# A change to a kernel

A Trainium2 kernel in raw Bass. Each change is traced through the code before it is run; then its result is given, and at the end why.

## The inputs

From the reference program:

~~~python
D_MODEL = 1024
BATCH = 1
SEQ = 1024
DEPTH = 1
DEC_BATCH = 8
DEC_SEQ = 8
PAST_LEN = 8192
PAGE_SIZE = 128
HEAD_DIM = 64
N_RET_HEADS = 8
N_ATT_HEADS = 8
RET_WIDTH = N_RET_HEADS * HEAD_DIM
ATT_WIDTH = N_ATT_HEADS * HEAD_DIM
MIX_WIDTH = RET_WIDTH + ATT_WIDTH
W_IN_COLS = 4 * RET_WIDTH + 3 * ATT_WIDTH
RET_CHUNK = 128
DIL_PATTERNS = ((128, 1), (512, 4), (2048, 16))
MAX_WINDOW = 2048
ATT_BLOCK = 128
N_BUCKETS = 32
MAX_DISTANCE = 2048
ROPE_BASE = 10000.0
D_FF = -(-8 * D_MODEL // (3 * 256)) * 256
NORM_EPS = 1e-6
GN_EPS = 1e-5
kernel_name = 'hymba_retention_dilated_swa_decoder_step'
_drawn_inputs = setup_inputs
def setup_inputs(seed: int = 0) -> dict:
    key = jax.random.key(seed)
    ks = jax.random.split(key, 20)
    f32 = jnp.float32
    L = min(MAX_WINDOW, PAST_LEN)
    nrm = lambda k, shape, s: jax.random.normal(k, shape, f32) * s
    gain = lambda k, shape: 1.0 + 0.05 * jax.random.normal(k, shape, f32)
    return {
        'x_prompt': nrm(ks[0], (BATCH, SEQ, D_MODEL), 1.0),
        'x_sample': nrm(ks[1], (DEC_BATCH, DEC_SEQ, D_MODEL), 1.0),
        'state_ret': nrm(ks[2], (DEPTH, DEC_BATCH, N_RET_HEADS, HEAD_DIM, HEAD_DIM), 1.0),
        'cache_k_win': nrm(ks[3], (DEPTH, DEC_BATCH, L, N_ATT_HEADS, HEAD_DIM), 1.0),
        'cache_v_win': nrm(ks[4], (DEPTH, DEC_BATCH, L, N_ATT_HEADS, HEAD_DIM), 1.0),
        'rel_bias': nrm(ks[5], (N_BUCKETS, N_ATT_HEADS), 0.5),
        'w_in': nrm(ks[6], (DEPTH, D_MODEL, W_IN_COLS), D_MODEL ** -0.5),
        'g_ret': gain(ks[7], (DEPTH, N_RET_HEADS, HEAD_DIM)),
        'w_out': nrm(ks[8], (DEPTH, MIX_WIDTH, D_MODEL), MIX_WIDTH ** -0.5),
        'g_pre_mix': gain(ks[9], (DEPTH, D_MODEL)),
        'g_post_mix': gain(ks[10], (DEPTH, D_MODEL)),
        'g_pre_ffn': gain(ks[11], (DEPTH, D_MODEL)),
        'g_post_ffn': gain(ks[12], (DEPTH, D_MODEL)),
        'w_gu': nrm(ks[13], (DEPTH, D_MODEL, 2 * D_FF), D_MODEL ** -0.5),
        'w_down': nrm(ks[14], (DEPTH, D_FF, D_MODEL), D_FF ** -0.5),
    }
def setup_inputs(seed=0):
    import zlib
    import numpy as np
    out = dict(_drawn_inputs(seed))
    spreads = {}
    factors = {}
    for name, (base, spread) in spreads.items():
        noise = np.random.default_rng([zlib.crc32(name.encode()), seed]).standard_normal(out[name].shape)
        drawn = base * np.exp(spread * noise) if base else spread * noise
        out[name] = __import__('jax').numpy.asarray(drawn.astype(out[name].dtype))
    for name, factor in factors.items():
        out[name] = (out[name] * factor).astype(out[name].dtype)
    return out
~~~

## The kernel

This version passes the check below. Parts that the changes do not touch are left out, as marked.

~~~python
import numpy as np
from contextlib import ExitStack
import concourse.bass as bass
from concourse import mybir
F32 = mybir.dt.float32
F32R = mybir.dt.float32r
ALU = mybir.AluOpType
ACT = mybir.ActivationFunctionType
AXX = mybir.AxisListType.X
D_MODEL, SEQ, DEC_B, DEC_T, PAST = 1024, 1024, 8, 8, 8192
HD, NH, NPAIR = 64, 8, 4
WID = NH * HD
ZC = 7 * WID
L = 2048
D_FF = 2816
NS = DEC_B * DEC_T
NTOK = SEQ + NS
KT = D_MODEL // 128
PT = SEQ // 128
TT = PT + 1
EPS, GN_EPS = 1e-6, 1e-5
NEG = -1e30
N_BUCKETS, MAX_DISTANCE = 32, 2048
WIDE, REST, STILES = 8, 1536, 11
TABW = 1152
# ... lines 26 to 83 left out
def copy_windows(eng, A, kept, row, n):
    flat = lambda name: A[name][0].rearrange("b l h d -> b (l h d)")
    for new, old in (("ks_sample", "cache_k_win"), ("vs_sample", "cache_v_win")):
        eng.dma_start(flat(new)[:, bass.ds(row * WID, n * WID)],
                      flat(old)[:, bass.ds(row * WID + DEC_T * WID, n * WID)]).then_inc(kept, 16)
# ... lines 89 to 96 left out
TAB_ROWS = 128
ORDER = (2, 0, 1, 3, 4, 5, 6)
ROTATED, GATED, SCALED = (1, 2), 3, 4
RING_Z = 4
class RetentionInputs:
    NAMES = (("gain_q", "c_gain_q"), ("gain_k", "c_gain_k"), ("mask", "c_mask"), ("mask_s", "c_mask_s"),
             ("final", "c_final"), ("last_s", "c_last_s"), ("chunk_s", "c_chunk_s"), ("bmask", "c_bmask"))
    def __init__(self, nc, ctx, A):
        sb = lambda n, s: ctx.enter_context(nc.sbuf_tensor(n, s, F32))
        self.A, self.base = A, nc.sbuf_base
        self.zr = [sb(f"zr{t}", [128, 4, NH, HD]) for t in range(2)]
        self.rope = sb("rope", [128, TT, 2, HD])
        self.tabs = {n: sb(n, A[c].shape) for n, c in self.NAMES}
        self.g_row = sb("g_row", [128, WID])
        self.landed = [nc.alloc_semaphore(f"zr_landed{t}") for t in range(TT)]
        self.tab_landed = nc.alloc_semaphore("tab_landed")
# ... lines 113 to 116 left out
            eng.dma_start(self.tabs[n][:], self.A[name]).then_inc(self.tab_landed, 16)
        eng.dma_start(self.g_row[:, :], self.A["g_ret"][0].rearrange("h d -> (h d)").partition_broadcast(128)).then_inc(self.tab_landed, 16)
# ... lines 119 to 125 stand in the diff
    x_v = [A["x_prompt"][0, t * 128:(t + 1) * 128, :] for t in range(PT)]
    x_v.append(A["x_sample"].rearrange("b t d -> (b t) d"))
    at = lambda k, t: TT * k + t
    pooled = lambda k: k in ROTATED or k == GATED
    high_at = lambda t: slice(t * 128, t * 128 + 128) if t < PT else slice(SEQ + NS, SEQ + 2 * NS)
    low_at = lambda t: slice(t * 128, t * 128 + 128) if t < PT else slice(SEQ, SEQ + NS)
    with ExitStack() as ctx:
        sb = lambda n, s, d=F32: ctx.enter_context(nc.sbuf_tensor(n, s, d))
        ps = lambda n, s: ctx.enter_context(nc.psum_tensor(n, s, F32))
        sem = lambda n: nc.alloc_semaphore("p1_" + n)
        w_raw = sb("w_raw", [128, 2, HK, WID])
        w_hi, w_lo = sb("w_hi", [128, 2, KT, WID], F32R), sb("w_lo", [128, 2, KT, WID], F32R)
        xt = [ret.zr[i][:, 0:2].rearrange("p a h d -> p (a h d)") for i in range(2)]
        squares = [ret.zr[i][:, 2:4].rearrange("p a h d -> p (a h d)") for i in range(2)]
# ... lines 140 to 145 left out
        z_out = sb("z_out", [128, RING_Z, WID])
        sums = sb("sums", [128, WID])
        part, turned_part = sb("part", [128, 2, NH, HD]), sb("turned_part", [128, 2, NH, HD])
        t_ps = [ps(f"t_ps{i}", [128, HK, 128]) for i in range(2)]
        z_ps = [ps(f"z_ps{i}", [128, WID]) for i in range(3)]
        row_ps = ps("row_ps", [128, 3, 512])
        x_landed = [sem(f"x_landed{i}") for i in range(2)]
        w_landed = [sem(f"w_landed{i}") for i in range(2)]
        g_landed, i_landed, g_turned, g_ready = map(sem, ("g_landed", "i_landed", "g_turned", "g_ready"))
        half_set, squared, mean_ready, rstd_ready, share_ready = map(
            sem, ("half_set", "squared", "mean_ready", "rstd_ready", "share_ready"))
# ... lines 157 to 166 stand in the diff
            if n >= RING_Z:
                eng.wait_ge(z_stored[n % RING_Z], 16 * (n // RING_Z))
            return z_out[:, n % RING_Z, :]
        with nc.Block() as block:
            @block.sync
            def _(sp):
                def load_half(k, q):
                    if k > 0:
                        sp.wait_ge(w_lo_ready, 2 * k + q - 1)
                    sp.dma_start(w_raw[:, q], w_v[q][:, :, ORDER[k] * WID:ORDER[k] * WID + WID]).then_inc(w_landed[q], 16)
# ... lines 177 to 179 left out
                def store_z(k, t):
# ... lines 181 to 185 left out
                    sp.dma_start(z[t * 128:t * 128 + n, ORDER[k] * WID:ORDER[k] * WID + WID],
                                 z_out[128 - n:128, at(k, t) % RING_Z, :]).then_inc(z_stored[at(k, t) % RING_Z], 16)
                sp.dma_start(ident[:, :], A["c_ident"]).then_inc(i_landed, 16)
# ... lines 189 to 193 left out
                sp.wait_ge(one_set, 1)
                sp.dma_start(rel[0:N_BUCKETS, :], A["rel_bias"]).then_inc(rel_landed, 16)
                sp.dma_start(dist[:, :], A["c_dist_p"]).then_inc(rel_landed, 16)
# ... lines 197 to 207 left out
                sp.wait_ge(row_ready, 3)
                sp.dma_start(tab_row, row[:, :]).then_inc(row_stored, 16)
                for k in range(1, GROUPS):
                    if k + 1 < GROUPS:
                        load_weights(k + 1)
                    if k == GROUPS - 2:
                        for m in range(RING_Z):
                            sp.wait_ge(z_stored[m], 16 * 4 * TT // RING_Z)
                        ret.load(sp, z, 0)
                        ret.load(sp, z, 1)
                    for t in range(TT):
                        store_z(k, t)
                        if k < 5 and t in (3, 7):
# ... lines 221 to 229 stand in the diff
                pool.memset(mhalf[:, :], -0.5).then_inc(half_set, 1)
                pool.memset(rel[:, :], 1.0).then_inc(one_set, 1)
# ... lines 232 to 235 left out
                def finish(k, t):
                    n, m = at(k, t), at(k - 1, t)
                    pool.wait_ge(z_evac, n + 1)
                    if k in ROTATED:
# ... lines 240 to 242 left out
                        gain = ret.tabs[("gain_q", "gain_k")[k - 1]]
# ... lines 244 to 246 left out
                    else:
                        pool.tensor_tensor(out_slot(pool, k, t), part[:, n % 2].rearrange("p h d -> p (h d)"),
                                           ret.g_row[:, :], ALU.mult).then_inc(pool_out, 1)
# ... lines 250 to 258 left out
                pool.wait_ge(ret.tab_landed, ret.TABS)
# ... lines 260 to 464 left out
class DistanceTables:
    K, KEYS = N_BUCKETS + 1, STILES * 128
    rows = staticmethod(lambda g: 66 if g == 2 else 99)
    def __init__(self, nc, ctx, A, tab, bias_p, bias_s):
        sb = lambda n, s, d=F32: ctx.enter_context(nc.sbuf_tensor(n, s, d))
        sem = lambda n: nc.alloc_semaphore("p0_" + n)
        self.A, self.tab, self.bias_p, self.bias_s = A, tab, bias_p, bias_s
# ... lines 472 to 476 left out
        (self.landed, self.samples_landed, self.ones_set, self.rel_t_ready, self.bias_done, self.bias_ready,
         self.bias_landed) = map(
            sem, ("landed", "samples_landed", "ones_set", "rel_t_ready", "bias_done", "bias_ready", "bias_landed"))
    def load(self, sp):
        sp.wait_ge(self.ones_set, 1)
        for n in range(3):
            sp.dma_start(self.rel[n * self.K:n * self.K + N_BUCKETS, :], self.A["rel_bias"]).then_inc(self.landed, 16)
        sp.dma_start(self.whose[:, :], self.A["c_whose"]).then_inc(self.landed, 16)
        sp.dma_start(self.dist_s[:, :, :], self.A["c_dist_s"]).then_inc(self.samples_landed, 16)
    def load_bias(self, eng):
        for h in range(NH):
            eng.dma_start(self.bias_p[:, h, :], bass.AP(tensor=self.tab.tensor, offset=h * TAB_ROWS * TABW + 127,
                                                        ap=[[TABW - 1, 128], [1, SEQ]])).then_inc(self.bias_landed, 16)
    def finish(self, sp):
        sp.wait_ge(self.bias_landed, 16 * NH)
    def clear(self, dve):
# ... lines 493 to 504 left out
    def build_samples(self, eng, copy, n, bank):
        eng.wait_ge(self.bias_done, n + 1)
        w = min(512, self.KEYS - 512 * n)
        copy(self.bias_s[:, 512 * n:512 * n + w], bank[:, 0:w]).then_inc(self.bias_ready, 1)
    def sample_products(self, pe, n, bank):
# ... lines 510 to 513 left out
        for g in range(3):
            k = self.rows(g)
# ... lines 516 to 522 stand in the diff
        sem = lambda n: nc.alloc_semaphore("p2_" + n)
        ret.zr += [sb(f"zr{t}", [128, 4, NH, HD]) for t in range(2, TT)]
        zr, landed = ret.zr, ret.landed
        mask, mask_s, final, last_s, chunk_s, bmask = (
            ret.tabs[n] for n in ("mask", "mask_s", "final", "last_s", "chunk_s", "bmask"))
        qT, kT = sb("qT2", [128, 2, NPAIR, 128]), sb("kT2", [128, 2, NPAIR, 128])
        inT = sb("inT", [128, 2, NPAIR, 128])
        S = sb("S", [128, 2, NPAIR, 128])
        kd = sb("kd", [NS, NH, HD])
        oc, sq = sb("oc", [128, 2, NH, HD]), sb("sq", [128, NH, HD])
        stat, mhalf = sb("stat2", [128, TT, 5, NH]), sb("mhalf2", [128, NH])
        mixr, S_out, S_last = kept_on
# ... lines 535 to 541 left out
        (state_landed, qk_turned, qkT_ready, inner_done, inT_ready, update_done, S_ready, last_ready, o_done, sum_ready,
         mean_ready, oc_ready, sq_ready, square_sum_ready, var_ready, rstd_ready, on_ready, mix_ready, cleared, qd_ready,
         kd_ready, vm_ready) = map(
            sem, ("state_landed", "qk_turned", "qkT_ready", "inner_done", "inT_ready", "update_done", "S_ready", "last_ready",
# ... lines 546 to 556 left out
        def one_sequence(eng, b):
            shape = [NS, b.stop - b.start, WID]
            eng.wait_ge(landed[SAMPLE], 16)
            eng.tensor_tensor(vm[:, b, :], head(SAMPLE, 2, 0, NH).unsqueeze(1).broadcast_to(shape),
                              spread(bmask[:, b], shape), ALU.mult).then_inc(vm_ready, 1)
        with nc.Block() as block:
            @block.sync
            def _(sp):
                def store(t):
                    rows = tile_rows(t)
                    sp.wait_ge(mix_ready, t + 1)
# ... lines 568 to 573 stand in the diff
                    sp.dma_start(S_in[HD * par:HD * par + HD, :, :, HD * par:HD * par + HD],
# ... lines 575 to 580 stand in the diff
                ahead(sp)
                sp.wait_ge(last_ready, 2)
                for par in range(2):
                    sp.dma_start(state_p.rearrange("(p r) d e -> r d p e", r=2)[par],
# ... lines 585 to 588 left out
            def _(pool):
                pool.memset(mhalf[:, :], -0.5).then_inc(cleared, 1)
                pool.memset(S[:, :, :, :], 0.0).then_inc(cleared, 1)
# ... lines 592 to 730 left out
            def _(pe):
# ... lines 732 to 806 left out
                keep_awake(pe, o_ps[0][:, :, :], ident[:, :], head(2, 0, 0, NH), 2)
def load_pair(eng, z, q_n, k_n, qk_landed, p):
    rows = z[0:SEQ, :].rearrange("(t p) c -> p t c", p=128)
    for n, dst in enumerate((q_n, k_n)):
        eng.dma_start(dst[:, :, :], rows[:, :, bass.ds((4 + n) * WID + p * 128, 128)]).then_inc(qk_landed, 16)
class Region:
    def __init__(self, nc, lo, hi):
        self.nc, self.next, self.hi = nc, lo, hi
    def __call__(self, name, shape, dtype=F32):
        here = self.next
# ... lines 817 to 823 stand in the diff
    parts = lambda g: 1 if tile(g) < 4 else 2
    def turn_at(g, r, i):
# ... lines 826 to 832 left out
    dve_count = lambda n: n + 1 - (n + 1) // RING
    with ExitStack() as ctx:
# ... lines 835 to 841 stand in the diff
        P_T = sb("P_T", [128, 2, 2, PT, 256])
        least, total, share = (sb(n, [128, UNITS, 2]) for n in ("least", "total", "share"))
        ones = spare("ones", [128, HD])
        S_ps = [ps(f"S_ps{r}", [128, SEQ]) for r in range(2)]
        T_ps = [ps(f"T_ps{i}", [128, 4, 128]) for i in range(RING)]
# ... lines 847 to 855 stand in the diff
                rows = z[0:SEQ, :].rearrange("(t p) c -> p t c", p=128)
                def load_values(p):
                    if p >= 2:
                        sp.wait_ge(V_done, 4 * (p - 1))
                    sp.dma_start(v_n[:, p % 2], rows[:, :, 6 * WID + p * 128:6 * WID + p * 128 + 128]).then_inc(v_landed[p % 2], 16)
                load_values(0)
                load_values(1)
                sp.wait_ge(sout_ready, 2 * NPAIR)
                for par in range(2):
                    sp.dma_start(state_s.rearrange("b (p r) d e -> r d b p e", r=2)[par],
                                 S_out[HD * par:HD * par + HD]).then_inc(retained[2], 16)
                ahead(sp)
                for p in range(NPAIR):
                    if p + 1 < NPAIR:
                        sp.wait_ge(T_done, prep_at(p, 3) + 1)
                        load_pair(sp, z, q_n, k_n, qk_landed, p + 1)
                    if 1 <= p < NPAIR - 1:
                        load_values(p + 1)
# ... lines 874 to 881 stand in the diff
            def _(pool):
                pool.memset(ones[:, :], 1.0).then_inc(ones_set, 1)
                clear(pool)
                for g in range(UNITS):
                    pool.wait_ge(share_ready, g + 1)
                    if g >= 2:
                        pool.wait_ge(V_done, g // 2)
                    for r in range(2):
                        pool.tensor_scalar(diag[:, g % 2, r], ident[:, :], share[:, g, r:r + 1], None,
                                           ALU.mult).then_inc(diag_ready, 1)
                    if g % 3 == 2 and 8 <= g < 29:
                        copy_windows(pool, A, kept, (g // 3 + 11) * SHARE, SHARE)
            @block.scalar
            def _(act):
# ... lines 896 to 900 left out
                def evacuate(g):
                    for r in range(2):
                        for i in range(parts(g)):
                            if on_act(turn_at(g, r, i)):
                                n, top = turn_at(g, r, i), min(tile(g) + 1 - 4 * i, 4)
                                act.wait_ge(T_done, n + 1)
                                if g >= 4:
                                    act.wait_ge(V_done, g // 2 - 1)
# ... lines 909 to 919 left out
                def replicate(b):
                    act.wait_ge(V_done, b + 1)
                    if b:
                        act.wait_ge(O_ready, b)
                    act.copy(rep[:, :], O_ps[:, 1, :]).then_inc(rep_ready, 1)
# ... lines 925 to 939 left out
            def _(dve):
# ... lines 941 to 947 left out
                def evacuate(g):
                    for r in range(2):
                        for i in range(parts(g)):
                            if not on_act(turn_at(g, r, i)):
                                n, top = turn_at(g, r, i), min(tile(g) + 1 - 4 * i, 4)
                                dve.wait_ge(T_done, n + 1)
                                if g >= 4:
                                    dve.wait_ge(V_done, g // 2 - 1)
# ... lines 956 to 966 left out
                def normalise(b):
                    p = b // 4
# ... lines 969 to 975 stand in the diff
                    dve.reciprocal(share[:, g], total[:, g]).then_inc(share_ready, 1)
                prepare(0)
# ... lines 978 to 991 left out
            def _(pe):
# ... lines 993 to 997 left out
                def prepare(p):
                    pe.wait_ge(qk_landed, 32 * p + 32)
# ... lines 1000 to 1027 left out
                def values(b):
# ... lines 1029 to 1033 left out
                    pe.wait_ge(diag_ready, 4 * b + 4)
                    if b:
                        pe.wait_ge(O_ready, b)
# ... lines 1037 to 1045 left out
                    mm.then_inc(V_done, 1)
# ... lines 1047 to 1058 left out
                keep_awake(pe, T_ps[0][:, :, :], ident[:, :], v_n[:, 0, 0:4, :], 4)
def load_keys(eng, A, z, K, landed, b):
    rows, par = window(A["cache_k_win"], b), b % 2
    eng.dma_start(K[:, par, 0:WIDE, :].rearrange("p j c -> p (j c)"), wide(rows, 0, WIDE)).then_inc(landed[par], 16)
    eng.dma_start(K[:, par, WIDE:WIDE + 2, :].rearrange("p j c -> p (j c)"), rest(rows)).then_inc(landed[par], 16)
    eng.dma_start(K[0:DEC_T, par, STILES - 1, :], z[SEQ + b * DEC_T:SEQ + b * DEC_T + DEC_T, 5 * WID:6 * WID]).then_inc(landed[par], 16)
def load_values(eng, A, z, V, landed, b):
    rows, dst = window(A["cache_v_win"], b), V[b % 2]
    eng.dma_start(dst[:, 0:WIDE, :].rearrange("p j c -> p (j c)"), wide(rows, 0, WIDE)).then_inc(landed[b % 2], 16)
    eng.dma_start(dst[:, WIDE:WIDE + 2, :].rearrange("p j c -> p (j c)"), rest(rows)).then_inc(landed[b % 2], 16)
    eng.dma_start(dst[0:DEC_T, STILES - 1, :], z[SEQ + b * DEC_T:SEQ + b * DEC_T + DEC_T, 6 * WID:7 * WID]).then_inc(landed[b % 2], 16)
def window(cache, b):
    return cache[0].rearrange("b l h d -> (b l) (h d)")[b * L:b * L + L, :]
def wide(rows, j, n):
# ... lines 1073 to 1079 stand in the diff
    tiles = lambda g: range(4 * g, min(4 * g + 4, STILES))
    keys = lambda g: slice(512 * g, min(512 * g + 512, KEYS))
# ... lines 1082 to 1090 left out
    with ExitStack() as ctx:
        sb = lambda n, s, d=F32: ctx.enter_context(nc.sbuf_tensor(n, s, d))
        ps = lambda n, s: ctx.enter_context(nc.psum_tensor(n, s, F32))
        sem = lambda n: nc.alloc_semaphore("p4_" + n)
        V = (V_first, sb("V_second", [128, STILES, WID]))
# ... lines 1096 to 1099 left out
        O, O_T = sb("O4", [128, 128]), sb("O_T4", [128, NPAIR, NS])
        T_ps = [ps(f"T4_ps{i}", [128, 4, 128]) for i in range(RING)]
# ... lines 1102 to 1115 stand in the diff
                    load_keys(sp, A, z, K, K_landed, b)
                for t in range(2):
                    out.load_rows(sp, t)
                    out.load_turned(sp, t)
                sp.wait_ge(T_done, key_at(DEC_B - 2, STILES - 1) + 1)
                out.load_weights(sp, 1, w_b)
# ... lines 1122 to 1129 stand in the diff
                pool.memset(Q[:, :, :, :], 0.0).then_inc(set_up, 1)
                out.split(pool)
# ... lines 1132 to 1136 left out
            def probs_out(eng, copy, evac, b, g):
                eng.wait_ge(V_done, b) if b else None
                evacuate(eng, copy, evac, b, prob_at(b, g), P_T[:, 4 * g:4 * g + len(tiles(g)), :])
            @block.scalar
            def _(act):
# ... lines 1142 to 1145 left out
                def scale(b):
                    act.wait_ge(V_done, b + 1)
                    act.wait_ge(share_ready, b + 1)
                    if b:
                        act.wait_ge(out_turned, b)
                    act.activation(O[:, :], O_ps[:, 0, :], ACT.Copy, scale=share[:, b:b + 1]).then_inc(O_ready, 1)
                def place(b):
                    act.wait_ge(out_turned, b + 1)
# ... lines 1154 to 1157 left out
                    x.then_inc(out_ready, 1)
# ... lines 1159 to 1292 left out
class Layout:
# ... lines 1294 to 1297 left out
    LATE = M_SPLIT + 4 * PIECE
# ... lines 1299 to 1301 left out
    BLOCK, SUM = PIECE // 2, 4 * 4 * 384
# ... lines 1303 to 1312 left out
    S2, S3 = LATE, LATE + 2 * SUM
# ... lines 1314 to 1319 left out
class Hidden:
    def __init__(self, nc):
        self.hi, self.lo = {}, {}
        here = Layout.H
        for q, c in ((0, 1), (0, 0), (1, 0), (1, 1), (0, 2), (1, 2)):
            n = CHUNKS[c][1]
            for part, kept in (("hi", self.hi), ("lo", self.lo)):
                kept[q, c] = nc.alloc_sbuf_tensor_at(f"h{q}{c}_{part}", [128, KT // 2, n], F32R, offset=here)
                here += 4 * (KT // 2) * n
        self.end = here
    def place(self, t, q):
        c = min(t // 3, 2)
        first = 128 * t - CHUNKS[c][0]
        return (q, c), (slice(None), slice(None), slice(first, first + tile_rows(t)))
class OutInputs:
    def __init__(self, nc, A, mix, mix_t):
        at = lambda n, s, o, d=F32: nc.alloc_sbuf_tensor_at(n, s, d, offset=o)
        self.A, self.mix, self.mix_t = A, mix, mix_t
# ... lines 1338 to 1345 left out
        self.w_landed = [nc.alloc_semaphore(f"w_landed{i}") for i in range(HELD)]
        self.m_landed, self.x_landed = ([nc.alloc_semaphore(f"{n}{i}") for i in range(2)] for n in ("m_landed", "ox_landed"))
        self.split_hi, self.split_lo = nc.alloc_semaphore("split_hi"), nc.alloc_semaphore("split_lo")
# ... lines 1349 to 1352 left out
    def load_rows(self, eng, t):
        n = tile_rows(t)
        eng.dma_start(self.m_n[0:n, t % 2, 0:WID], self.mix[t * 128:t * 128 + n, :]).then_inc(self.m_landed[t % 2], 16)
# ... lines 1356 to 1368 left out
class OutProjection:
    def __init__(self, nc, ctx, A, x_mid, h, ident, kept, inputs, w_b):
        at = lambda n, s, o, d=F32: nc.alloc_sbuf_tensor_at(n, s, d, offset=o)
        ps = lambda n, s: ctx.enter_context(nc.psum_tensor(n, s, F32))
        sem = lambda n: nc.alloc_semaphore("p5_" + n)
        self.A, self.x_mid, self.h, self.ident, self.kept, self.inputs, self.w_b = A, x_mid, h, ident, kept, inputs, w_b
# ... lines 1375 to 1382 left out
        self.sample_low, self.folded = sem("sample_low"), sem("folded")
        self.m_ps, self.x_ps = ps("m5_ps", [128, KT // 2, 128]), [ps(f"x5_ps{i}", [128, KT // 2, 128]) for i in range(2)]
        self.y_ps = [ps(f"y5_ps{i}", [128, D_MODEL]) for i in range(2)]
        self.xm_stored = [sem(f"xm_stored{i}") for i in range(2)]
        (self.g_post_landed, self.g_landed, self.w_hi_ready, self.w_lo_ready, self.set_up, self.g_turned, self.g_ready,
         self.m_turned, self.m_hi_ready, self.m_lo_ready, self.y_done, self.y_squared, self.y_mean, self.y_rstd, self.y_ready,
         self.xm_ready, self.xm_squared, self.xm_mean, self.xm_rstd, self.xn_ready, self.x_turned, self.hg_ready, self.hi_ready,
         self.lo_ready) = map(
            sem, ("g_post_landed", "g_landed", "w_hi_ready", "w_lo_ready", "set_up", "g_turned", "g_ready", "m_turned",
                  "m_hi_ready", "m_lo_ready", "y_done", "y_squared", "y_mean", "y_rstd", "y_ready", "xm_ready", "xm_squared",
                  "xm_mean", "xm_rstd", "xn_ready", "x_turned", "hg_ready", "hi_ready", "lo_ready"))
    HK = KT // 2
# ... lines 1395 to 1407 stand in the diff
            self.inputs.load_rows(sp, t)
            sp.wait_ge(self.m_lo_ready, t - 1)
            self.inputs.load_turned(sp, t)
            sp.wait_ge(self.xm_ready, t - 1)
            self.inputs.load_x(sp, t)
            store(t - 2)
        store(PT - 1)
        sp.wait_ge(self.y_done, TT)
    def store_last(self, sp):
        sp.wait_ge(self.xm_ready, TT)
        sp.dma_start(self.x_mid[SEQ:NTOK, :], self.xm[0:NS, PT % 2, :]).then_inc(self.xm_stored[PT % 2], 16)
# ... lines 1419 to 1421 left out
    def gpsimd(self, pool):
        pool.memset(self.mhalf[:, :], -0.5).then_inc(self.set_up, 1)
        pool.wait_ge(self.set_up, 1)
        for t in range(TT):
# ... lines 1426 to 1428 left out
            pool.wait_ge(self.inputs.x_landed[t % 2], 16 * (t // 2) + 16)
# ... lines 1430 to 1433 left out
            pool.tensor_tensor(self.xm[:, t % 2, :], self.y[:, :], self.inputs.x_n[:, t % 2, :], ALU.add).then_inc(self.xm_ready, 1)
# ... lines 1435 to 1447 left out
    def scalar(self, act, split_gate_up):
# ... lines 1449 to 1457 left out
        for k in range(HELD):
            if k == 1:
                mix_high(0)
            act.wait_ge(self.inputs.w_landed[k], 32)
            act.copy(self.inputs.w_hi[1][:, k, :], self.w_b[:, k, :]).then_inc(self.w_hi_ready, 1)
# ... lines 1463 to 1596 left out
PRODUCTS = 7
P1, P2, P6, P7, P5, P4, P3 = range(PRODUCTS)
class Count:
    GROUPS = D_FF // 256
# ... lines 1601 to 1631 left out
    def used(cls, n):
# ... lines 1633 to 1638 left out
            return cls.made(g, 1, cls.CLOSES[r - 12]) if r >= 12 else cls.made(g, 0, cls.CLOSES[r if r < 4 else r - 4])
        m = n - cls.END
# ... lines 1641 to 1647 stand in the diff
    STEPS = GROUPS * P3
    PACED = [(24 + 5 * n // 3, 24 + 5 * (n + 1) // 3) for n in range(Count.CHAINS - 2)]
# ... lines 1650 to 1655 left out
    with ExitStack() as ctx:
        at = lambda n, s, o, d=F32: nc.alloc_sbuf_tensor_at(n, s, d, offset=o)
        ps = lambda n, s: ctx.enter_context(nc.psum_tensor(n, s, F32))
        out = OutProjection(nc, ctx, A, x_mid, h, ident, kept, inputs, w_b)
        sem = lambda n: nc.alloc_semaphore("p6_" + n)
# ... lines 1661 to 1696 left out
        raw_landed, step_landed = [sem(f"raw_landed{i}") for i in range(2)], [sem(f"step_landed{i}") for i in range(4)]
        last_landed, x_landed = [sem(f"last_landed{i}") for i in range(2)], [sem(f"x_landed{i}") for i in range(2)]
        (first_landed, down_landed, g_landed, f_stored, f_sum_stored, t_stored, y_stored) = map(
            sem, ("first_landed", "down_landed", "g_landed", "f_stored", "f_sum_stored", "t_stored", "y_stored"))
        (half_set, s2_formed, s_formed, s3_formed, s_hi_ready, s3_hi_ready, s_ready, s3_ready) = map(
            sem, ("half_set", "s2_formed", "s_formed", "s3_formed", "s_hi_ready", "s3_hi_ready", "s_ready", "s3_ready"))
        (hi_ready, lo_ready, t_ready, done, held_ready, silu_ready, c_ready, f_ready, f_s_hi, f_s_ready, f_sum_ready,
         t_down_ready) = map(sem, ("hi_ready", "lo_ready", "t_ready", "done", "held_ready", "silu_ready", "c_ready", "f_ready",
                                   "f_s_hi", "f_s_ready", "f_sum_ready", "t_down_ready"))
        (sample_low, folded, y_copied, y_added, last_hi_ready, last_lo_ready, squared, mean_ready, rstd_ready, scaled,
         y_ready) = map(sem, ("sample_low", "folded", "y_copied", "y_added", "last_hi_ready", "last_lo_ready", "squared",
# ... lines 1708 to 1738 left out
        with nc.Block() as block:
            @block.sync
            def _(sp):
                def load_first(eng):
# ... lines 1743 to 1746 left out
                def load_gate_up(g, hh):
# ... lines 1748 to 1759 left out
                def store_f(g):
                    sp.wait_ge(f_ready, 6 * g + 6)
                    for p, sub, cols in ((P1, 0, late), (P2, 1, late), (P4, 1, early)):
                        sp.dma_start(f_d[p, g], f[:, sub, cols]).then_inc(f_stored, 16)
                def store_f_sums(g):
                    for n, p in enumerate((P5, P6, P3, P7)):
                        sp.wait_ge(f_sum_ready, 4 * g + n + 1)
                        sp.dma_start(f_d[p, g], f_sums[n][:, :]).then_inc(f_sum_stored, 16)
                def store_t(g):
                    for n in range(4):
                        sp.wait_ge(t_down_ready, 4 * g + n + 1)
                        sp.dma_start(wt_d[n, g], t_down[n][:, :]).then_inc(t_stored, 16)
                def load_operands(p, g, dst, landed):
# ... lines 1773 to 1776 left out
                    sp.dma_start(dst[:, 0, :], f_d[p, g]).then_inc(landed, 16)
# ... lines 1778 to 1780 left out
                    else:
                        sp.wait_ge(t_stored, 64 * g + 64)
                        sp.dma_start(dst[:, 1, :], wt_d[{P7: 0, P6: 1, P4: 2, P5: 3}[p], g]).then_inc(landed, 16)
# ... lines 1784 to 1795 left out
                def load_x(i):
                    t = FINAL[i]
# ... lines 1798 to 1804 stand in the diff
                out.store_last(sp)
                load_down(0)
                load_gate_up(1, 0)
                load_gate_up(1, 1)
                out.all_stored(sp)
                store_t(0)
                for g in range(1, GROUPS):
                    store_f(g - 1)
                    if g < LAST:
                        load_gate_up(g + 1, 0)
# ... lines 1815 to 2477 left out
OUTPUTS = {
    "y_prompt": (1, SEQ, D_MODEL), "y_sample": (DEC_B, DEC_T, D_MODEL),
    "state_p": (1, 1, NH, HD, HD), "k_prompt": (1, 1, SEQ, NH, HD), "v_prompt": (1, 1, SEQ, NH, HD),
    "state_s": (1, DEC_B, NH, HD, HD), "ks_sample": (1, DEC_B, L, NH, HD), "vs_sample": (1, DEC_B, L, NH, HD),
}
def hymba_layer(nc, A):
    scratch = lambda n, s: nc.dram_tensor(n, s, F32, kind="Internal").ap()
    z, mix = scratch("z_scratch", [NTOK, ZC]), scratch("mix_scratch", [NTOK, WID])
    mix_t = scratch("mix_t_scratch", [WID, NTOK])
    x_mid, tab = scratch("x_mid_scratch", [NTOK, D_MODEL]), scratch("tab_scratch", [NH, TAB_ROWS, TABW])
    tab_row = scratch("tab_row_scratch", [NH, TABW])
    f_d = scratch("f_scratch", [PRODUCTS, D_FF // 256, 128, 512])
    wt_d = scratch("wt_scratch", [4, D_FF // 256, 128, 512])
    kept = nc.alloc_semaphore("kept")
    with nc.sbuf_tensor("ident", [128, 128], F32) as ident, ExitStack() as for_retention:
# ... lines 2493 to 2502 stand in the diff
        q_landed = nc.alloc_semaphore("q_landed")
        with_2_3, with_2_4, with_3_4 = ExitStack(), ExitStack(), ExitStack()
        hold = lambda life, side, name, shape, dtype=F32: life.enter_context(nc.sbuf_tensor(name, shape, dtype, side=side))
        bias_s = hold(with_2_4, "right", "bias_s", [128, STILES * 128])
        bias_p = hold(with_2_3, "left", "bias_p", [128, NH, SEQ])
        q_n, k_n = (hold(with_2_3, "left", n, [128, PT, 128]) for n in ("q_n", "k_n"))
        kept_on = [hold(with_2_3, "left", n, s) for n, s in (("mixr", [128, 2, WID]), ("S_out", [128, DEC_B, NPAIR, HD]),
                                                             ("S_last", [128, NPAIR, HD]))]
        sout_ready = nc.alloc_semaphore("sout_ready")
# ... lines 2512 to 2517 stand in the diff
        def clear_padding(pool):
            for pad in (K[:, 0, STILES - 1, :], K[:, 1, STILES - 1, :], V[:, STILES - 1, :]):
                pool.memset(pad, 0.0).then_inc(padded, 1)
        def load_first_window(sp):
            sp.wait_ge(padded, 3)
# ... lines 2523 to 2541 stand in the diff
    nc = bacc.Bacc("TRN2", target_bir_lowering=False, num_devices=1)
    arrays = {n: np.ascontiguousarray(a) for n, a in inputs.items()}
    arrays.update(shape_constants())
    A = {n: nc.dram_tensor(n, a.shape, mybir.dt.from_np(a.dtype), kind="ExternalInput").ap() for n, a in arrays.items()}
    for n, shape in OUTPUTS.items():
        A[n] = nc.dram_tensor(n, shape, F32, kind="ExternalOutput").ap()
# ... lines 2548 to 2550 left out
~~~

## The check

Each version is built for the chip and then run in the instruction-level simulator with its race detector on. The run must end, and the outputs must be finite and agree with the reference within bounds. A version can fail by a data race, a semaphore race, a deadlock, NaN or inf, wrong values, a read of memory that it has not written, or a refusal by the build. The simulator fills memory that was never written with NaN and refuses most reads of bytes that still belong to an earlier tile.

## Change 1, to the kernel above

~~~diff
--- before.py
+++ after.py
@@ -119,7 +119,7 @@
     def load(self, eng, z, t):
         n = tile_rows(t)
         eng.dma_start(self.zr[t][0:n].rearrange("p a h d -> p (a h d)"), z[t * 128:t * 128 + n, 0:4 * WID]).then_inc(self.landed[t], 16)
-def in_projection(nc, A, z, h_hi, h_lo, ident, kept, tab_row, tab, ret):
+def in_projection(nc, A, z, h_hi, h_lo, ident, kept, tab_row, tab, ret, z_stored, tab_stored):
     GROUPS = ZC // WID
     HK = KT // 2
     w_v = A["w_in"][0].rearrange("(q k p) n -> q p k n", q=2, p=128)
@@ -157,10 +157,9 @@
         turned, hg_ready, hi_ready, lo_ready = map(sem, ("turned", "hg_ready", "hi_ready", "lo_ready"))
         w_hi_ready, w_lo_ready = sem("w_hi_ready"), sem("w_lo_ready")
         z_done, z_evac, part_ready, pool_out = sem("z_done"), sem("z_evac"), sem("part_ready"), sem("pool_out")
-        z_stored = [sem(f"z_stored{i}") for i in range(RING_Z)]
         sample_low, folded = sem("sample_low"), sem("folded")
-        one_set, rel_landed, row_done, row_ready, row_stored, tab_stored = map(
-            sem, ("one_set", "rel_landed", "row_done", "row_ready", "row_stored", "tab_stored"))
+        one_set, rel_landed, row_done, row_ready, row_stored = map(
+            sem, ("one_set", "rel_landed", "row_done", "row_ready", "row_stored"))
         own = lambda t: slice(128 - tile_rows(t), 128)
         def out_slot(eng, k, t):
             n = at(k, t)
@@ -221,9 +220,6 @@
                             h = 2 * (k - 1) + t // 7
                             sp.wait_ge(row_stored, 16)
                             sp.dma_start(tab[h], tab_row[h:h + 1, :].broadcast_to([TAB_ROWS, TABW])).then_inc(tab_stored, 16)
-                for m in range(RING_Z):
-                    sp.wait_ge(z_stored[m], 16 * ((GROUPS * TT - m + RING_Z - 1) // RING_Z))
-                sp.wait_ge(tab_stored, 16 * NH)
             @block.gpsimd
             def _(pool):
                 pool.memset(stat[:, :, :], 1.0).then_inc(half_set, 1)
@@ -516,7 +512,7 @@
             mm = pe.matmul(bank[:, 0:w], self.rel_t[0:k, g].rearrange("n p c r t -> n (p c r t)"),
                            self.dist_s[0:k, g, 512 * n:512 * n + w], start=(g == 0), stop=(g == 2))
         mm.then_inc(self.bias_done, 1)
-def retention(nc, A, z, mix, ident, ret, state_p, tab, bias_p, bias_s, kept_on, stored, sout_ready, ahead):
+def retention(nc, A, z, mix, ident, ret, state_p, tab, bias_p, bias_s, kept_on, stored, sout_ready, z_stored, tab_stored, ahead):
     with ExitStack() as ctx:
         sb = lambda n, s, d=F32: ctx.enter_context(nc.sbuf_tensor(n, s, d))
         ps = lambda n, s: ctx.enter_context(nc.psum_tensor(n, s, F32))
@@ -568,6 +564,8 @@
                     sp.dma_start(mix[t * 128:t * 128 + rows, :], mixr[0:rows, t % 2, :]).then_inc(mix_stored[t % 2], 16)
                 for t in range(2, TT):
                     ret.load(sp, z, t)
+                for m in range(RING_Z):
+                    sp.wait_ge(z_stored[m], 16 * ((ZC // WID * TT - m + RING_Z - 1) // RING_Z))
                 tables.load(sp)
                 sp.wait_ge(cleared, 4)
                 for par in range(2):
@@ -575,6 +573,7 @@
                                  A["state_ret"][0].rearrange("b (p r) d e -> r d b p e", r=2)[par]).then_inc(state_landed, 16)
                 store(0)
                 store(1)
+                sp.wait_ge(tab_stored, 16 * NH)
                 tables.load_bias(sp)
                 for t in range(2, PT):
                     store(t)
@@ -817,7 +816,7 @@
         self.next += 4 * int(np.prod(shape[1:]))
         assert self.next <= self.hi, name
         return self.nc.alloc_sbuf_tensor_at(name, shape, dtype, offset=here)
-def prompt_attention(nc, A, z, mix_t, kept, bias, ident, q_n, k_n, qk_landed, clear, ahead, second_keys, spare, retained, state_s, S_out, sout_ready):
+def prompt_attention(nc, A, z, mix_t, kept, bias, ident, q_n, k_n, qk_landed, clear, ahead, second_keys, spare, retained, state_s, S_out, sout_ready, O_stored):
     UNITS, LAST = NPAIR * PT, NPAIR * PT - 1
     RING, PER_PAIR = 3, 28
     pair, tile = (lambda g: g // PT), (lambda g: g % PT)
@@ -835,7 +834,8 @@
         sb = lambda n, s, d=F32: ctx.enter_context(nc.sbuf_tensor(n, s, d))
         ps = lambda n, s: ctx.enter_context(nc.psum_tensor(n, s, F32))
         sem = lambda n: nc.alloc_semaphore("p3_" + n)
-        S, O_T = spare("S3", [128, 2, 2, SEQ]), sb("O_T", [128, 2, SEQ])
+        S = spare("S3", [128, 2, 2, SEQ])
+        O_T = (sb("O_T_even", [128, SEQ]), spare("O_T_odd", [128, SEQ]))
         diag, rep = spare("diag", [128, 2, 2, 128]), spare("rep", [128, 256])
         v_n = sb("v_n", [128, 2, PT, 128])
         qT, kT = sb("qT", [128, SEQ]), sb("kT", [128, SEQ])
@@ -847,9 +847,9 @@
         O_ps = ps("O_ps", [128, 2, 256])
         v_landed = [sem(f"v_landed{i}") for i in range(2)]
         (act_evac, dve_evac, ones_set, S_done, E_ready, P_ready, T_done, share_ready, diag_ready, rep_ready,
-         V_done, O_ready, O_stored) = map(
+         V_done, O_ready) = map(
             sem, ("act_evac", "dve_evac", "ones_set", "S_done", "E_ready", "P_ready", "T_done", "share_ready",
-                  "diag_ready", "rep_ready", "V_done", "O_ready", "O_stored"))
+                  "diag_ready", "rep_ready", "V_done", "O_ready"))
         with nc.Block() as block:
             @block.sync
             def _(sp):
@@ -874,8 +874,9 @@
                     if p == 1:
                         second_keys(sp)
                     sp.wait_ge(O_ready, 4 * p + 4)
-                    sp.dma_start(mix_t[p * 128:p * 128 + 128, 0:SEQ], O_T[:, p % 2]).then_inc(O_stored, 16)
-                sp.wait_ge(O_stored, 16 * NPAIR)
+                    if p == NPAIR - 1:
+                        sp.wait_ge(O_stored, 16 * (NPAIR - 1))
+                    sp.dma_start(mix_t[p * 128:p * 128 + 128, 0:SEQ], O_T[p % 2][:, :]).then_inc(O_stored, 16)
                 for sem_stored, count in zip(retained, (80, 64, 64)):
                     sp.wait_ge(sem_stored, count)
             @block.gpsimd
@@ -969,7 +970,7 @@
                     dve.wait_ge(rep_ready, b + 1)
                     if p >= 2:
                         dve.wait_ge(O_stored, 16 * (p - 1))
-                    dve.tensor_tensor(O_T[:, p % 2, 256 * (b % 4):256 * (b % 4) + 256], O_ps[:, 0, :], rep[:, :],
+                    dve.tensor_tensor(O_T[p % 2][:, 256 * (b % 4):256 * (b % 4) + 256], O_ps[:, 0, :], rep[:, :],
                                       ALU.mult).then_inc(O_ready, 1)
                 def reciprocal(g):
                     dve.wait_ge(P_ready, 2 * g + 2)
@@ -1073,7 +1074,7 @@
     return rows.rearrange("(p x) c -> p (x c)", x=16)[:, j * WID:(j + n) * WID]
 def rest(rows):
     return rows[REST:L, :].rearrange("(g x) c -> g (x c)", x=16)[:, WIDE * WID:].rearrange("g (x c) -> g x c", x=4)
-def sample_attention(nc, A, z, mix_t, bias_s, ident, K, V_first, q_n, K_landed, V_landed, q_landed, out, w_b):
+def sample_attention(nc, A, z, mix_t, bias_s, ident, K, V_first, q_n, K_landed, V_landed, q_landed, out, w_b, prompt_stored, samples_stored):
     RING, GROUPS, EARLY_KEYS = 4, 3, 7
     KEYS = STILES * 128
     PER = STILES + GROUPS
@@ -1102,14 +1103,15 @@
         S_ps = ps("S4_ps", [128, GROUPS * 512])
         O_ps = ps("O_ps4", [128, 4, 128])
         (set_up, q_turned, Q_ready, T_done, act_evac, dve_evac, S_done, E_ready, P_ready, share_ready, V_done, O_ready,
-         out_turned, out_ready, stored) = map(
+         out_turned, out_ready) = map(
             sem, ("set_up", "q_turned", "Q_ready", "T_done", "act_evac", "dve_evac", "S_done", "E_ready", "P_ready",
-                  "share_ready", "V_done", "O_ready", "out_turned", "out_ready", "stored"))
+                  "share_ready", "V_done", "O_ready", "out_turned", "out_ready"))
         with nc.Block() as block:
             @block.sync
             def _(sp):
                 sp.wait_ge(set_up, 2)
                 load_values(sp, A, z, V, V_landed, 1)
+                sp.wait_ge(prompt_stored, 16 * NPAIR)
                 out.load_weights(sp, 0, out.w_a)
                 for b in range(2, DEC_B):
                     sp.wait_ge(T_done, key_at(b - 2, STILES - 1) + 1)
@@ -1122,8 +1124,7 @@
                 for t in range(2):
                     out.load_x(sp, t)
                 sp.wait_ge(out_ready, DEC_B)
-                sp.dma_start(mix_t[:, SEQ:NTOK].rearrange("(p c) n -> c p n", c=128), O_T[:, :, :]).then_inc(stored, 16)
-                sp.wait_ge(stored, 16)
+                sp.dma_start(mix_t[:, SEQ:NTOK].rearrange("(p c) n -> c p n", c=128), O_T[:, :, :]).then_inc(samples_stored, 16)
             @block.gpsimd
             def _(pool):
                 pool.memset(V[1][:, STILES - 1, :], 0.0).then_inc(set_up, 1)
@@ -1395,13 +1396,14 @@
     half = lambda self, t, q: 2 * t + q + 1
     def rows_ready(self, pe, t):
         pe.wait_ge(self.lo_ready, self.half(t, 1))
-    def sync(self, sp, load_gate_up):
+    def sync(self, sp, load_gate_up, samples_stored):
         def store(t):
             sp.wait_ge(self.xm_ready, t + 1)
             n = tile_rows(t)
             sp.dma_start(self.x_mid[t * 128:t * 128 + n, :], self.xm[0:n, t % 2, :]).then_inc(self.xm_stored[t % 2], 16)
         sp.dma_start(self.g_rows[:, :], self.A["g_pre_ffn"][0].rearrange("(k p) -> k p", p=128)).then_inc(self.g_landed, 16)
         sp.dma_start(self.g_post[:, :], self.A["g_post_mix"][0].partition_broadcast(128)).then_inc(self.g_post_landed, 16)
+        sp.wait_ge(samples_stored, 16)
         load_gate_up(sp)
         for t in range(2, TT):
             sp.wait_ge(self.m_turned, t - 1)
@@ -1641,7 +1643,7 @@
         if 2 * cls.SUMMED_AT <= m < 2 * cls.SUMMED_AT + 4:
             return cls.summed(cls.GROUPS - 1, m - 2 * cls.SUMMED_AT)
         return cls.stepped((m if m < 2 * cls.SUMMED_AT else m - 4) // 2)
-def out_and_ffn(nc, A, z, x_mid, h, f_d, wt_d, ident, kept, inputs, w_b):
+def out_and_ffn(nc, A, z, x_mid, h, f_d, wt_d, ident, kept, inputs, w_b, samples_stored):
     HK, SUB, GROUPS = KT // 2, 2, Count.GROUPS
     LAST, RING, LEAD = GROUPS - 1, Count.RING, 6
     LATE_PAIRS = 2
@@ -1798,7 +1800,7 @@
                     if i >= 2:
                         sp.wait_ge(y_ready, i - 1)
                     sp.dma_start(x_m[i % 2][at_rows(t), :], x_mid[t * 128:t * 128 + tile_rows(t), :]).then_inc(x_landed[i % 2], 16)
-                out.sync(sp, load_first)
+                out.sync(sp, load_first, samples_stored)
                 for hh in range(2):
                     c = hh * D_FF + 128
                     sp.dma_start(raw[hh][:, :, 128:256], w_gu[:, :, c:c + 128]).then_inc(raw_landed[hh], 16)
@@ -2493,10 +2495,12 @@
         spare_from = nc.sbuf_base
         ret = RetentionInputs(nc, for_retention, A)
         spare_to = nc.sbuf_base
+        z_stored = [nc.alloc_semaphore(f"z_stored{i}") for i in range(RING_Z)]
+        tab_stored = nc.alloc_semaphore("tab_stored")
         with nc.cleanup_on_exit():
             with nc.sbuf_tensor("h_hi", [128, KT, SEQ + 2 * NS], F32R) as h_hi, \
                  nc.sbuf_tensor("h_lo", [128, KT, SEQ], F32R) as h_lo:
-                in_projection(nc, A, z, h_hi, h_lo, ident, kept, tab_row, tab, ret)
+                in_projection(nc, A, z, h_hi, h_lo, ident, kept, tab_row, tab, ret, z_stored, tab_stored)
         sems = lambda name, n: [nc.alloc_semaphore(f"{name}{i}") for i in range(n)]
         qk_landed, padded = nc.alloc_semaphore("qk_landed"), nc.alloc_semaphore("padded")
         K_landed, V_landed = sems("K_landed", 2), sems("V_landed", 2)
@@ -2512,6 +2516,7 @@
         retained = [nc.alloc_semaphore(n) for n in ("mix_stored0", "mix_stored1", "state_stored")]
         with nc.cleanup_on_exit():
             retention(nc, A, z, mix, ident, ret, A["state_p"][0, 0], tab, bias_p, bias_s, kept_on, retained, sout_ready,
+                      z_stored, tab_stored,
                       lambda sp: load_pair(sp, z, q_n, k_n, qk_landed, 0))
         K, V = hold(with_3_4, "right", "K", [128, 2, STILES, WID]), hold(with_3_4, "right", "V_first", [128, STILES, WID])
         q_s = hold(with_3_4, "right", "q_s", [NS, WID])
@@ -2523,19 +2528,21 @@
             load_keys(sp, A, z, K, K_landed, 0)
             load_values(sp, A, z, (V,), V_landed, 0)
             sp.dma_start(q_s[:, :], z[SEQ:NTOK, 4 * WID:5 * WID]).then_inc(q_landed, 16)
+        prompt_stored, samples_stored = nc.alloc_semaphore("prompt_stored"), nc.alloc_semaphore("samples_stored")
         prompt_attention(nc, A, z, mix_t, kept, bias_p, ident, q_n, k_n, qk_landed, clear_padding, load_first_window,
                          lambda sp: load_keys(sp, A, z, K, K_landed, 1),
-                         Region(nc, spare_from, spare_to), retained, A["state_s"][0], kept_on[1], sout_ready)
+                         Region(nc, spare_from, spare_to), retained, A["state_s"][0], kept_on[1], sout_ready, prompt_stored)
         with_2_3.close()
         for_retention.close()
         assert nc.sbuf_base <= BASE, nc.sbuf_base
         out = OutInputs(nc, A, mix, mix_t)
         w_b = K[:, 0, 0:2 * HELD, :].rearrange("p (k a) c -> p k (a c)", a=2)
         with nc.sbuf_tensor("out_inputs", [128, (Layout.W_B - Layout.W_A) // 4], F32):
-            sample_attention(nc, A, z, mix_t, bias_s, ident, K, V, q_s, K_landed, V_landed, q_landed, out, w_b)
+            sample_attention(nc, A, z, mix_t, bias_s, ident, K, V, q_s, K_landed, V_landed, q_landed, out, w_b,
+                             prompt_stored, samples_stored)
         with_3_4.close()
         with_2_4.close()
-        out_and_ffn(nc, A, z, x_mid, Hidden(nc), f_d, wt_d, ident, kept, out, w_b)
+        out_and_ffn(nc, A, z, x_mid, Hidden(nc), f_d, wt_d, ident, kept, out, w_b, samples_stored)
 def kernel(**inputs):
     import concourse.bacc as bacc
     from concourse.bass_utils import run_bass_kernel_spmd
~~~

### Trace

1. The hunks, in order.
- `in_projection` takes `z_stored` and `tab_stored` as arguments.
- The local semaphores of those names go, and the `map` tuple drops to five names against five strings.
- The final waits on `z_stored` and `tab_stored` leave its SP block.
- `retention` takes both. SP waits on `z_stored` after the zr loads and before `tables.load(sp)`, and on `tab_stored` before `tables.load_bias(sp)`.
- `prompt_attention` takes `O_stored`. `O_T` splits into `O_T_even` (frame) and `O_T_odd` (`spare`). A wait of 48 precedes the last store, and the final wait of 64 goes.
- `sample_attention` takes `prompt_stored` and waits for 64 before the first `load_weights`. Its last store increments `samples_stored`, with no wait after it.
- `OutProjection.sync` waits `samples_stored` at 16 before `load_gate_up(sp)`, and `out_and_ffn` passes it through.
- `hymba_layer` allocates the semaphores and passes them.

2. Counts for z. There are `ZC // WID * TT` = 7 * 9 = 63 stores. The formula gives 16, 16, 16 and 15 stores for m = 0..3, so the waits are 256, 256, 256 and 240. Stores 0, 4, ..., 60 make 16 for slot 0 and 3, ..., 59 make 15 for slot 3. The values are reachable, because every store was issued earlier on SP.
Can a partial count satisfy them? The Trainium skill's DMA page warns about two DMAs in flight on one semaphore. `out_slot` makes the writer of product n wait for `16 * (n // RING_Z)`, so one slot has only one store in flight, and the final wait is the full count.

3. DRAM z, first readers. Tiles 0 and 1 load inside `in_projection` after `z_stored[m] >= 16*4*TT//RING_Z` = 144, which is nine stores per slot, 36 in all. Those are groups k = 0..3, and `ORDER[0:4]` is 2, 0, 1, 3, exactly columns 0 to 4*WID.
In `retention`, `ret.load` for t = 2..8 precedes the new wait but reads the same columns, `0:4 * WID`. The wait of 144 already came earlier on SP, so these reads meet finished data. `load_pair` reads columns 4 and 5 groups in; it is `ahead(sp)`, after the full wait. The printed loads of z in later phases follow on SP too.

4. DRAM `tab`. Eight stores (k = 1..4, t = 3 and 7) give 128. `load_bias` is the printed reader, and the line right above it is `sp.wait_ge(tab_stored, 16 * NH)`. Its source `tab_row` is DRAM scratch, with no printed writer besides phase 1. That pair is ordered.

5. Semaphore lifetime. `z_stored` and `tab_stored` are allocated before the `cleanup_on_exit` around `in_projection`, as `kept` and `ret.landed` are. DMAs already cross that exit on `ret.landed[0]` and `[1]`. Five more semaphores stay held.

6. SBUF under the pending z stores. Stores 59 to 62 may still read `z_out` when the frame closes. What covers those bytes before the wait of step 2?
Offsets from `spare_to`: h_hi 36864, h_lo 32768, w_raw 16384, w_hi 32768 and w_lo 32768 end at 151552; lines 140 to 145 add an unseen amount; then `z_out` takes 8192.
Retention on the left side: bias_p 32768, q_n and k_n 8192, mixr 4096, S_out 8192 and S_last 1024 end at 54272. zr[2..8] take 57344, to 111616. qT, kT, inT and S take 16384, to 128000. kd, oc, sq, stat and mhalf end at 137664.

7. So the seven zr loads issued before the wait land below 111616, while `z_out` lies at or above 151552. The printed Pool memsets of `S` and `mhalf2` end at 137664 and also miss it. What lies above 137664 is in left-out lines: S_in, qdm and the distance tables.
The DMA loads of S_in and of the tables stand after the wait on SP. Memsets of S_in or of the tables' rel are not behind it. Whether one of them reaches `z_out` depends on those left-out lines and cannot be settled here. This is the main open risk.

8. `O_T`. Even p uses the frame tensor and odd p the spare one, each [128, 1024], 4096 bytes. Pairs 0 and 2 use even, 1 and 3 odd. DVE indexes `O_T[p % 2]` at columns 256 * (b % 4), up to 1024: in bounds. The reuse wait for p >= 2 is untouched.
Are the spare bytes free? S3 takes the first 16384, where zr0 and zr1 lie, and `O_T_odd` the next 4096, over `rope`. `rope`'s use in the printed lines belongs to phase 1. The printed spare tensors sum to 16384 + 4096 + 2048 + 1024 + 256 = 23808. The region holds 16384 + 4608 + 2048 = 23040 plus eight tables. Those include masks, whose shapes are not printed, so it very probably fits.

9. End of the prompt phase. At p = 3 SP waits for 48, all three earlier stores, before issuing the fourth. So only the store reading `O_T_odd` outlives the phase, and `O_T_even` may be released. `O_T_odd` lies 16384 to 20480 above `spare_from`.
In sample attention that range falls inside `out_inputs`, if its `W_B - W_A` bytes cover it. The printed DMA into `out.w_a` is after `sp.wait_ge(prompt_stored, 16 * NPAIR)` = 64. `load_values(..., 1)` writes `V_second`, which sits after `out_inputs`. `out.split(pool)` needs landed weights by its role, though its body is unseen.

10. DRAM `mix_t`. `load_turned` for t = 0 and 1 follows the wait of 64 on SP. The sample columns `SEQ:NTOK` belong to t = 8. That load comes in the loop of `sync`, after `sp.wait_ge(samples_stored, 16)`, so its rows are complete.

11. `O_T4`, 1024 bytes, is still being read when `out_and_ffn` starts. SP's g loads precede the wait, and other engines start independently, for instance `act.copy(self.inputs.w_hi[1]...)` once weights landed. The fixed offsets of those buffers are left out, so an overlap is neither shown nor excluded.

12. Deadlock. Each moved wait is for DMAs SP issued earlier, and none needs work from an engine that waits on SP's later instructions. `tables.load` is delayed by DMA time only. The moved operands are the same kinds as before, so no engine rule is newly touched.

13. Weighing. DRAM orders, counts and queue positions all close. The even and odd split leaves precisely the tensor that the 64 wait covers. The riskiest access is a write by a compute engine over `z_out` early in retention. For the visible writes the offsets of step 7 close it; the unseen S_in and table clears, and the `O_T4` bytes, leave a data race possible. A pass is forecast with a moderate margin, and a race is the likeliest failure.

Verdict before the run: it passes the check (chance of passing: 60 in 100).

### Result

The version passed the check. It also gave the right result on a Trainium2 chip.

## Why change 1 passed

A near version failed with a semaphore race:

~~~text
SemaphoreRace: SP (I-2747) waits for semaphore $127 prompt_stored >= 48, which can be met by SP (I-2742) (incremented it to 48) and also by SP (I-2744) (incremented it to 64): on hardware the wait may pass after either.
~~~

From that version to this one:

~~~diff
--- before.py
+++ after.py
@@ -875,6 +875,7 @@
                         second_keys(sp)
                     sp.wait_ge(O_ready, 4 * p + 4)
+                    if p == NPAIR - 1:
+                        sp.wait_ge(O_stored, 16 * (NPAIR - 1))
                     sp.dma_start(mix_t[p * 128:p * 128 + 128, 0:SEQ], O_T[p % 2][:, :]).then_inc(O_stored, 16)
-                sp.wait_ge(O_stored, 16 * (NPAIR - 1))
                 for sem_stored, count in zip(retained, (80, 64, 64)):
                     sp.wait_ge(sem_stored, count)
~~~

The place most easily broken is the last `mix_t` store of `prompt_attention`. It is no longer waited for in that block; the wait for all four, `sp.wait_ge(prompt_stored, 16 * NPAIR)` = 64, now stands in `sample_attention`. An intermediate wait for 48 is still needed, because `O_T_even` is in the frame that closes.

Here `sp.wait_ge(O_stored, 16 * (NPAIR - 1))` runs when `p == NPAIR - 1`, before the fourth `sp.dma_start(mix_t[...])`. Only three increments exist by then, so 48 means stores 0, 1 and 2 are complete. The fourth reads `O_T[3 % 2]`, which is `O_T_odd` in `spare`, outside the frame.

The near version waited for 48 after issuing the fourth store. Its message says so: the wait "can be met by" I-2742, reaching 48, "and also by" I-2744, reaching 64. The deciding rule is the message's: a wait may not be satisfiable by a later increment that is ordered neither after the wait nor after the increments it counts. The skill's DMA page gives the hardware ground: two in-flight DMAs sharing a semaphore let one's engine completions fill the other's count, so even `O_T_even`'s store could be unfinished at 48. The near version on a chip: not run.

The trace in hindsight. Step 9 decided it: SP waits for 48 "before issuing the fourth", so only the store of `O_T_odd` outlives the phase. It gave the order, though not that the reverse order would be a semaphore race; step 2 cited the shared-semaphore hazard only for `z_stored`. Steps 7 and 11 left S_in, the table clears and the `O_T4` bytes open on left-out lines, and step 8 guessed the region's size; the passing run found no fault in any of them in the simulator, and the build's `Region` assertion held.

To carry over. When a DMA store is left in flight past the end of a phase, check that any wait for a partial count on its semaphore is issued before that store, or that the store's increment is ordered after the increments the wait counts, and that the store's source lies outside the memory released there, or that nothing writes those bytes before the store has been waited for.
